# A change to a kernel

A Trainium2 kernel in Tile. Each change is traced through the code before it is run; then its result is given, and at the end why.

## The inputs

From the reference program:

~~~python
D_MODEL = 2048
BATCH = 1
SEQ = 512
DEPTH = 1
DEC_BATCH = 1
DEC_SEQ = 64
PAST_LEN = 1024
CHUNK = 64
GDN_HEADS = 16
GDN_DK = 128
GDN_DV = 128
GDN_WIDTH = GDN_HEADS * GDN_DV
CONV_W = 4
CONV_CH = 2 * GDN_HEADS * GDN_DK + GDN_WIDTH
ATT_HEADS = 16
KV_HEADS = 2
HEAD_DIM = 128
ATT_WIDTH = ATT_HEADS * HEAD_DIM
IDX_HEADS = 16
IDX_DIM = 64
TOPK_MAX = 256
Q_BLOCK = 128
REL_BUCKETS = 32
REL_MAX_DIST = 128
EPS = 1e-6
IN_SIZES = (CONV_CH, GDN_WIDTH, GDN_HEADS, GDN_HEADS,
            ATT_WIDTH, KV_HEADS * HEAD_DIM, KV_HEADS * HEAD_DIM, ATT_WIDTH,
            IDX_HEADS * IDX_DIM, IDX_DIM, IDX_HEADS,
            D_MODEL, D_MODEL)
IN_DIM = sum(IN_SIZES)
kernel_name = 'hybrid_gdn_dsa_stream_step'
_drawn_inputs = setup_inputs
def setup_inputs(seed: int = 0) -> dict:
    key = jax.random.key(seed)
    ks = jax.random.split(key, 24)
    f32 = jnp.float32
    def nrm(k, shape, s):
        return jax.random.normal(k, shape, f32) * s
    dt = jnp.exp(jax.random.uniform(ks[15], (DEPTH, GDN_HEADS), f32, math.log(1e-3), math.log(1e-1)))
    return {
        'x_prompt': nrm(ks[0], (BATCH, SEQ, D_MODEL), 1.0),
        'x_sample': nrm(ks[1], (DEC_BATCH, DEC_SEQ, D_MODEL), 1.0),
        'c_prompt': nrm(ks[2], (BATCH, D_MODEL), 1.0),
        'c_sample': nrm(ks[3], (DEC_BATCH, D_MODEL), 1.0),
        'cache_k': nrm(ks[4], (DEPTH, DEC_BATCH, PAST_LEN, KV_HEADS, HEAD_DIM), 1.0),
        'cache_v': nrm(ks[5], (DEPTH, DEC_BATCH, PAST_LEN, KV_HEADS, HEAD_DIM), 1.0),
        'cache_idx_k': nrm(ks[6], (DEPTH, DEC_BATCH, PAST_LEN, IDX_DIM), 1.0),
        'state_gdn': nrm(ks[7], (DEPTH, DEC_BATCH, GDN_HEADS, GDN_DK, GDN_DV), 0.1),
        'state_conv': nrm(ks[8], (DEPTH, DEC_BATCH, CONV_W - 1, CONV_CH), 1.0),
        'norm_w': 1.0 + nrm(ks[9], (DEPTH, D_MODEL), 0.02),
        'w_ada': nrm(ks[10], (DEPTH, D_MODEL, 3 * D_MODEL), 0.5 * D_MODEL ** -0.5),
        'b_ada': nrm(ks[11], (DEPTH, 3 * D_MODEL), 0.02),
        'w_in': nrm(ks[12], (DEPTH, D_MODEL, IN_DIM), D_MODEL ** -0.5),
        'w_conv': nrm(ks[13], (DEPTH, CONV_W, CONV_CH), CONV_W ** -0.5),
        'a_log': jnp.log(jax.random.uniform(ks[14], (DEPTH, GDN_HEADS), f32, 1.0, 16.0)),
        'dt_bias': dt + jnp.log(-jnp.expm1(-dt)),
        'gdn_norm_w': 1.0 + nrm(ks[16], (DEPTH, GDN_DV), 0.02),
        'w_branch_a': nrm(ks[17], (DEPTH, GDN_WIDTH, D_MODEL), GDN_WIDTH ** -0.5),
        'w_branch_b': nrm(ks[18], (DEPTH, ATT_WIDTH, D_MODEL), ATT_WIDTH ** -0.5),
        'w_out': nrm(ks[19], (DEPTH, D_MODEL, D_MODEL), D_MODEL ** -0.5),
        'rel_bias': nrm(ks[20], (REL_BUCKETS, ATT_HEADS), 0.5),
        'final_norm_w': 1.0 + nrm(ks[21], (D_MODEL,), 0.02),
    }
def setup_inputs(seed=0):
    import zlib
    import numpy as np
    out = dict(_drawn_inputs(seed))
    spreads = {}
    factors = {'cache_k': 6.431,
     'cache_v': 5.317,
     'cache_idx_k': 6.13,
     'gdn_norm_w': 8.0,
     'rel_bias': 7.501,
     'final_norm_w': 2.764}
    for name, (base, spread) in spreads.items():
        noise = np.random.default_rng([zlib.crc32(name.encode()), seed]).standard_normal(out[name].shape)
        drawn = base * np.exp(spread * noise) if base else spread * noise
        out[name] = __import__('jax').numpy.asarray(drawn.astype(out[name].dtype))
    for name, factor in factors.items():
        out[name] = (out[name] * factor).astype(out[name].dtype)
    return out
~~~

## The kernel

This version passes the check below. Parts that the changes do not touch are left out, as marked.

~~~python
import math
from contextlib import ExitStack
import concourse.bass as bass
import concourse.tile as tile
from concourse import mybir
F32 = mybir.dt.float32
F32R = mybir.dt.float32r
I32 = mybir.dt.int32
AF = mybir.ActivationFunctionType
ALU = mybir.AluOpType
AX = mybir.AxisListType
PSUM = bass.MemoryType.PSUM
DRAM = bass.MemoryType.DRAM
D = 2048
KO = 16
TP = 512
TS = 64
T = 576
TX = 579
# ... lines 20 to 42 left out
class Plan:
# ... lines 44 to 46 left out
        self.ready, self.by = {}, {}
# ... lines 48 to 50 left out
        self.held, self.users, self.last, self.banks = {}, {}, {}, {}
# ... lines 52 to 95 left out
    def spawn(self, gen):
        t = Task(gen)
        t.due = self.pe
        self.tasks.append(t)
# ... lines 100 to 142 left out
        self.held[key] = self.held.get(key, 0) + 1
# ... lines 144 to 149 left out
    def use(self, key, task):
        self.users.setdefault(key, []).append(task)
        return task
    def wait(self, *ts):
        while not all(t.done for t in ts):
            yield 200
class Kern(Plan):
# ... lines 157 to 193 left out
    def two(self, g, hi, lo):
        self.A.activation(hi, g, AF.Copy)
        self.V.tensor_tensor(lo, g, hi.bitcast(F32), op=ALU.subtract)
    def add(self, name, srcs, act, epi, pre=None):
        self.stream.append(dict(name=name, srcs=srcs, act=act, epi=epi, pre=pre))
    def win(self, name, c, epi, pre=None, n=128):
        self.add(name, [(self.i["w_in"][0], c, n)], lambda: self.h, epi, pre)
    def load(self, n):
        if n >= len(self.stream):
            return
        d = self.stream[n]
        m = d["m"] = sum(w for _, _, w in d["srcs"])
        raw = d["raw"] = self.wp.tile([128, 2048], F32, tag="wraw", name=f"wraw{n}")
        r3 = raw[:, :KO * m].rearrange("p (k m) -> p k m", m=m)
        at = 0
        for src, c, w in d["srcs"]:
            self.S.dma_start(r3[:, :, at:at + w], src[:, c:c + w].rearrange("(k p) m -> p k m", p=128))
            at += w
    def split(self, n, q, of=4):
# ... lines 213 to 215 left out
        if q == 0:
            d["hi"] = self.wp.tile([128, 2048], F32R, tag="whi", name=f"whi{n}")
            d["lo"] = self.wp.tile([128, 2048], F32R, tag="wlo", name=f"wlo{n}")
        w = KO * d["m"] // of
        s = slice(w * q, w * q + w)
        self.A.activation(d["hi"][:, s], d["raw"][:, s], AF.Copy)
        self.G.tensor_tensor(d["lo"][:, s], d["raw"][:, s], d["hi"][:, s].bitcast(F32), op=ALU.subtract)
    def half(self, n, s, ps, ks, hook=None):
        d = self.stream[n]
        m = d["m"]
        hi = d["hi"][:, :KO * m].rearrange("p (k m) -> p k m", m=m)
        lo = d["lo"][:, :KO * m].rearrange("p (k m) -> p k m", m=m)
# ... lines 228 to 230 left out
        for k in ks:
            for w, x in ((hi, ah), (hi, al), (lo, ah)):
# ... lines 233 to 237 left out
    def run_tile(self, n):
# ... lines 239 to 244 left out
        def hook1(i):
            if i == 10:
                self.load(n + 3)
# ... lines 248 to 251 left out
    def consts(self, ctx):
# ... lines 253 to 261 left out
        self.px = ctx.enter_context(tc.tile_pool(name="px", bufs=2, space=PSUM))
        self.pc = ctx.enter_context(tc.tile_pool(name="pc", bufs=2, space=PSUM))
        self.po = ctx.enter_context(tc.tile_pool(name="po", bufs=1, space=PSUM))
        self.dp = ctx.enter_context(tc.tile_pool(name="dp", bufs=1, space=DRAM))
        dt = self.dp.tile
        self.d_g = dt([16, TX], F32, name="d_g")
        self.d_kT = dt([2, 128, T], F32, name="d_kT")
        self.d_v = dt([T, 256], F32, name="d_v")
        self.d_oa = dt([H, 128, T], F32, name="d_oa")
        self.d_gb = dt([H, 128, T], F32, name="d_gb")
        self.d_t = dt([2, KO, 128, T], F32, name="d_t")
        self.d_ya = dt([KO, 128, T], F32, name="d_ya")
        self.d_F = dt([16, 128, 384], F32, name="d_F")
    def tr(self, name):
        return self.bank(self.px, "tr", 2, name)
    def tp(self, name):
        return self.bank(self.pc, "pc", 2, name)
    def now(self, gen):
        try:
            while True:
                c = next(gen)
                self.pe += c
        except StopIteration as e:
            return e.value
    def rows_load(self, pool, parts, name, q):
        n = sum(p.shape[0] for p in parts)
        r = pool.tile([n, 128], F32, name="rows" + name, bufs=1)
        at = 0
        for p in parts:
            q.dma_start(r[at:at + p.shape[0], :], p)
            at += p.shape[0]
        return r
    def rows_T(self, r, out, scale=None):
        n = r.shape[0]
        ps = self.now(self.tr("rowsps"))
        self.T32(ps[:, :n], r)
        if scale is None:
            self.V.tensor_copy(out, ps[:, :n])
        else:
            self.V.tensor_scalar(out, ps[:, :n], scale, None, op0=ALU.mult)
    def small_vectors(self, pool, rows):
        cp, V, A = self.cp, self.V, self.A
        ra, w0, w1, s0, s1 = rows
        v = cp.tile([128, 65], F32, name="veca")
        self.rows_T(ra, v)
        self.nw, self.bada, self.gnw = v[:, 0:16], v[:, 16:64], v[:, 64:65]
        self.cw = cp.tile([128, 4, 48], F32, name="cw")
        f = self.cw.rearrange("p a b -> p (a b)")
        self.rows_T(w0, f[:, 0:96], 0.5)
        self.rows_T(w1, f[:, 96:192], 0.5)
        self.cst = cp.tile([128, 3, 48], F32, name="cst")
        f = self.cst.rearrange("p a b -> p (a b)")
        self.rows_T(s0, f[:, 0:96])
        self.rows_T(s1, f[:, 96:144])
        self.newc = cp.tile([128, 6, 48], F32, name="newc")
    def c_vectors(self, pool, cr):
        V, A = self.V, self.A
        ct = pool.tile([32, 128], F32, name="ctanh", bufs=1)
        A.activation(ct, cr, AF.Tanh, scale=0.5)
        V.scalar_tensor_tensor(ct, ct, 1.0, cr, op0=ALU.add, op1=ALU.mult)
        V.tensor_scalar(ct, ct, 0.5, None, op0=ALU.mult)
        ps = self.now(self.tr("cps"))
        self.T32(ps[:, :32], ct)
        self.cs = self.cp.tile([128, KO, 2], F32, name="cs")
        V.tensor_copy(self.cs, ps[:, :32].rearrange("p (s k) -> p k s", s=2))
        c4 = pool.tile([128, KO, 4], F32R, name="c4", bufs=1)
        self.two(self.cs, c4[:, :, 0:2], c4[:, :, 2:4])
        return c4
    def start(self, ctx, hctx):
        nc, tc, i, A, V, G, S = self.nc, self.tc, self.i, self.A, self.V, self.G, self.S
        hp = hctx.enter_context(tc.tile_pool(name="hp", bufs=1))
        hh = hp.tile([128, KO, T], F32R, name="hh")
        hl = hp.tile([128, KO, T], F32R, name="hl")
        self.h = (hh, hl)
        self.wp = ctx.enter_context(tc.tile_pool(name="wp", bufs=2, side="right"))
        r = lambda a: a.rearrange("o (n p) -> (o n) p", p=128)
        with tc.tile_pool(name="x0", bufs=2, side="right", reuse_waits="tile") as xp:
            cr = self.rows_load(xp, [r(i["c_prompt"]), r(i["c_sample"])], "c", S)
            order = [(g, w, c) for g in range(4) for w in range(2) for c in range(KO)]
            raws = {}
            def load(n):
# ... lines 343 to 351 stand in the diff
            for t in range(5):
                n = 128 if t < 4 else 64
                x = xp.tile([128, D], F32, name=f"x{t}", bufs=1)
                src = i["x_prompt"][0, 128 * t:128 * t + 128, :] if t < 4 else i["x_sample"][0]
                xs.append((x, src, n))
            w = i["w_conv"].rearrange("o j (n p) -> (o j n) p", p=128)
            s = i["state_conv"].rearrange("l b j (n p) -> (l b j n) p", p=128)
            rows = [self.rows_load(xp, [r(i["norm_w"]), r(i["b_ada"]), i["gdn_norm_w"]], "a", A),
                    self.rows_load(xp, [w[0:96]], "w0", A), self.rows_load(xp, [w[96:192]], "w1", A),
                    self.rows_load(xp, [s[0:96]], "s0", A), self.rows_load(xp, [s[96:144]], "s1", A)]
            A.dma_start(self.tri, i["k_tri"])
            A.dma_start(self.mE, i["k_mask"])
            A.dma_start(self.diag, i["k_diag"])
            ss = xp.tile([128, 5], F32, name="ss", bufs=1)
            V.memset(ss, 1.0)
            s16 = xp.tile([128, 5, 16], F32, name="s16", bufs=1)
            fill, acc, mod = [], {}, {}
            def square(t, q):
                n = 128 if t < 4 else 64
                scr = xp.tile([128, T], F32, tag="ht", name=f"sq{t}{q}")
                a = xs[t][:n, 512 * q:512 * q + 512]
                if t % 2:
                    G.tensor_tensor(scr[:n, :512], a, a, op=ALU.mult)
                else:
                    A.activation(scr[:n, :512], a, AF.Square)
                V.tensor_reduce(s16[:n, t, 4 * q:4 * q + 4], scr[:n, :512].rearrange("p (a b) -> p a b", b=128), axis=AX.X, op=ALU.add)
            def norm():
                for t in range(5):
                    n = 128 if t < 4 else 64
                    V.tensor_reduce(ss[:n, t:t + 1], s16[:n, t, :], axis=AX.X, op=ALU.add)
                V.tensor_scalar(ss, ss, 1.0 / D, EPS, op0=ALU.mult, op1=ALU.add)
                rs = self.rsqrt(xp, ss, [128, 5], "rx")
                for t in range(5):
                    n = 128 if t < 4 else 64
                    V.tensor_scalar(xs[t][:n], xs[t][:n], rs[:n, t:t + 1], None, op0=ALU.mult)
            def fin(g, w):
                row = xp.tile([4, T], F32, tag="ht", name=f"row{g}{w}")
                V.tensor_copy(row[:, :512], acc[w][:4, :])
                def f():
                    ps = self.now(self.tr(f"adaT{g}{w}"))
                    for j in range(4):
                        self.T32(ps[:, 4 * j:4 * j + 4], row[:, 128 * j:128 * j + 128])
                    m = mod[g, w] = xp.tile([128, 4, 2], F32, tag=f"mod{w}", name=f"mod{g}{w}")
                    v = ps[:, 0:16].rearrange("p (a b) -> p a b", b=4)
                    b = self.bada[:, 16 * w + 4 * g:16 * w + 4 * g + 4]
                    V.tensor_tensor(m, v[:, :, 0:2], b.unsqueeze(2).to_broadcast([128, 4, 2]), op=ALU.add)
                    V.tensor_tensor(m, m, v[:, :, 2:4], op=ALU.add)
                    if w:
                        V.scalar_tensor_tensor(m, m, 1.0, self.nw[:, 4 * g:4 * g + 4].unsqueeze(2).to_broadcast([128, 4, 2]),
                                               op0=ALU.add, op1=ALU.mult)
                return f
            def feature(g, j):
                def f():
                    k = 4 * g + j
                    sh, a = mod[g, 0], mod[g, 1]
                    ps, ps2 = self.now(self.bank(self.px, "tr", 2, f"xT{k}", 2))
                    for t in range(4):
                        self.T32(ps[:, 128 * t:128 * t + 128], xs[t][:, 128 * k:128 * k + 128])
                    self.T32(ps2[:, :64], xs[4][:64, 128 * k:128 * k + 128])
                    def f1():
                        h = xp.tile([128, T], F32, tag="ht", name=f"h{k}")
                        V.tensor_scalar(h[:, :TP], ps, a[:, j, 0:1], sh[:, j, 0:1], op0=ALU.mult, op1=ALU.add)
                        V.tensor_scalar(h[:, TP:], ps2[:, :64], a[:, j, 1:2], sh[:, j, 1:2], op0=ALU.mult, op1=ALU.add)
                        def f2():
                            A.activation(hh[:, k, :], h, AF.Copy)
# ... lines 417 to 425 stand in the diff
            pss = [self.pm.tile([128, 512], F32, tag="mm", name=f"mmp{x}") for x in range(3)]
            pss.append(self.po.tile([128, 512], F32, tag="po", name="mmp3"))
            todo = [(t, q) for t in range(5) for q in range(4)]
            late, todo_f, after, budget = [], [], [], 0
# ... lines 430 to 440 stand in the diff
                else:
# ... lines 442 to 448 stand in the diff
                    xs[n // 4] = x
                if todo and n >= 7 + 4 * todo[0][0]:
                    square(*todo.pop(0))
                if n == 10:
                    self.small_vectors(xp, rows)
                if n == 29:
                    norm()
                if n in (20, 26):
                    self.load((n - 20) // 6)
                if 32 <= n < 48 and n % 2 == 0:
                    self.split((n - 32) // 8, (n - 32) // 2 % 4)
                if n == 52:
                    self.load(2)
                if c == 0:
                    acc[w] = self.now(self.tp(f"ada{g}{w}"))
                for j, ww in enumerate((hi, lo)):
                    self.mm(acc[w][:4, :], c4[:, c, :], ww, start=c == 0 and j == 0, stop=c == KO - 1 and j == 1)
                budget = min(budget + 330, 760)
                while n >= 48 and budget > 0 and fill:
                    budget -= 380
                    fill.pop(0)()
                for f in late:
                    f()
                late = []
                if todo_f and n % 3 == 0:
                    todo_f.pop(0)()
                if c == KO - 1:
                    late.append(fin(g, w))
                    if w:
                        for j in range(4):
                            todo_f.append(feature(g, j))
            for f in late:
                f()
            while todo_f or after:
                run_after()
                if todo_f:
                    todo_f.pop(0)()
            for f in fill:
                f()
        return pss
    def misc_epi(self, ps, s):
        sl = slice(288 * s, 288 * s + 288)
        if s == 0:
            self.mT = self.p1.tile([128, T], F32, name="mT", bufs=1)
        self.A.activation(self.mT[:112, sl], ps[:112, :288], AF.Copy)
        self.V.tensor_copy(self.kiT[64:128, sl], ps[:64, :288])
        if s == 1:
            self.misc_task = self.spawn(self.misc())
    def misc(self):
        i, o, p, A, V, G, mT = self.i, self.o, self.p1, self.A, self.V, self.G, self.mT
        cp = self.cp
        yield [mT]
        V.tensor_copy(self.kiT[0:64, 0:T], mT[0:64, :])
        mt = p.tile([128, 5, 112], F32, name="mt", bufs=1)
        G.memset(mt[64:128, 4, :], 0.0)
        pt = yield from self.tr("mtp")
        for t in range(4):
            self.T32(pt[:, 112 * t:112 * t + 112], mT[:112, 128 * t:128 * t + 128])
        V.tensor_copy(mt[:, 0:4, :].rearrange("p a b -> p (a b)"), pt[:, :448])
        pt = yield from self.tr("mtp2")
        self.T32(pt[:64, :112], mT[:112, TP:T])
        V.tensor_copy(mt[:64, 4, :], pt[:64, :112])
        dtb = p.tile([128, 2, 16], F32, name="dtb", bufs=1)
        self.S.dma_start(dtb[:, 0, :], i["dt_bias"].partition_broadcast(128).rearrange("p a b -> p (a b)"))
        self.S.dma_start(dtb[:, 1, :], i["a_log"].partition_broadcast(128).rearrange("p a b -> p (a b)"))
        yield [mt]
        self.S.dma_start(o["new_idx_k_prompt"].rearrange("l b (t p) c -> p (l b t) c", p=128), mt[:, 0:4, 0:64])
        self.S.dma_start(o["new_idx_k_sample"].rearrange("l b p c -> p (l b) c"), mt[:64, 4:5, 0:64])
        V.tensor_scalar(self.wi, mt[:, 0:4, 64:80], 1.0 / 32, None, op0=ALU.mult)
        v = mt[:64, 4, 64:80].rearrange("p (a b) -> p a b", b=2)
        for s in range(2):
            V.tensor_scalar(self.wis[64 * s:64 * s + 64, :], v[:, :, s], 1.0 / 32, None, op0=ALU.mult)
        sh = [128, 5, 16]
        beta = self.beta
        A.activation(beta, mt[:, :, 80:96], AF.Tanh, scale=0.5)
        V.tensor_scalar(beta, beta, 0.5, 0.5, op0=ALU.mult, op1=ALU.add)
        yield [dtb]
        ea = p.tile([128, 16], F32, name="ea", bufs=1)
        A.activation(ea, dtb[:, 1, :], AF.Exp)
        x = p.tile(sh, F32, name="sx", bufs=1)
        V.tensor_tensor(x, mt[:, :, 96:112], dtb[:, 0, :].unsqueeze(1).to_broadcast(sh), op=ALU.add)
        e = p.tile(sh, F32, name="se", bufs=1)
        nx = p.tile(sh, F32, name="snx", bufs=1)
        V.tensor_scalar(nx, x, -1.0, None, op0=ALU.mult)
        V.tensor_tensor(e, x, nx, op=ALU.min)
        yield [e]
        A.activation(e, e, AF.Exp)
        yield [e]
        u = p.tile(sh, F32, name="su", bufs=1)
        V.tensor_scalar(u, e, 1.0, None, op0=ALU.add)
        ln = p.tile(sh, F32, name="sln", bufs=1)
        yield [u]
        A.activation(ln, u, AF.Ln)
        z = p.tile(sh, F32, name="sz", bufs=1)
        yield [ln]
        V.tensor_scalar(u, u, -1.0, None, op0=ALU.add)
        V.tensor_scalar(z, u, 0.0, None, op0=ALU.is_equal)
        V.tensor_tensor(u, u, z, op=ALU.add)
        V.reciprocal(u, u)
        V.tensor_tensor(u, u, ln, op=ALU.mult)
        V.tensor_tensor(u, u, z, op=ALU.add)
        V.tensor_tensor(e, e, u, op=ALU.mult)
        V.scalar_tensor_tensor(x, x, 0.0, e, op0=ALU.max, op1=ALU.add)
        g = p.tile(sh, F32, name="g", bufs=1)
        V.scalar_tensor_tensor(g, x, -1.0, ea.unsqueeze(1).to_broadcast(sh), op0=ALU.mult, op1=ALU.mult)
        yield [g]
        gc = self.gc
        gl = p.tile(sh, F32, name="gl", bufs=1)
        for j, dst in ((0, gc), (1, gl)):
            pt = yield from self.tr(f"gcp{j}")
            for t in range(5):
                self.mm(pt[:, 16 * t:16 * t + 16], self.tri[:, j, :], g[:, t, :])
            V.tensor_copy(dst.rearrange("p a b -> p (a b)"), pt[:, :80])
        yield [gl]
        gr = p.tile([16, TX], F32, name="gr", bufs=1)
        G.memset(gr[:, TP:TP + 3], 0.0)
        pt = yield from self.tr("grp")
        for t in range(4):
            self.mm(pt[:16, 128 * t:128 * t + 128], g[:, t, :], self.tri[:, 0, :])
        V.tensor_copy(gr[:, :TP], pt[:16, :])
# ... lines 569 to 577 left out
    def cache_idx(self):
# ... lines 579 to 584 left out
        for g in range(2):
# ... lines 586 to 588 left out
            self.V.tensor_copy(self.kiT[:, T + 512 * g:T + 512 * g + 512], pt)
            yield None
    def kv_epi(self, which, n):
        def epi(ps, s):
            if s == 0:
                self.room("kvT", 2)
                self.kvT[which, n] = self.p1.tile([128, T], F32, tag="kvT", name=f"kvT{which}{n}")
# ... lines 596 to 600 left out
    def kv(self, which, n, kT):
# ... lines 602 to 614 left out
        self.T32(pt[:64, :128], kT[:, TP:T])
        V.tensor_copy(tok[:64, 4, 128 * n:128 * n + 128], pt[:64, :128])
        yield [tok]
        if n == 1:
            if which == "v":
                self.S.dma_start(self.d_v[0:TP].rearrange("(t p) c -> p t c", p=128), tok[:, 0:4, :])
                self.S.dma_start(self.d_v[TP:T], tok[:64, 4, :])
            self.S.dma_start(o[f"new_{which}_prompt"].rearrange("l b (t p) n c -> p (l b t) (n c)", p=128), tok[:, 0:4, :])
            self.S.dma_start(o[f"new_{which}_sample"].rearrange("l b p n c -> p (l b) (n c)"), tok[:64, 4:5, :])
    def qi_epi(self, m):
        def epi(ps, s):
# ... lines 626 to 630 left out
            else:
# ... lines 632 to 636 left out
                self.score_tasks.append(self.use("qi", self.spawn(self.score(m, self.qi, qs))))
        return epi
    def score(self, m, qi, qs):
# ... lines 640 to 646 left out
        for s in range(2):
            R = slice(64 * s, 64 * s + 64)
            for t in (3, 2, 1):
                nk = 128 * t + 128
                units.append((qi[R, 128 * t:128 * t + 128], self.kiT[R, :nk], nk, accs[t],
                              self.wi[:, t, 2 * m + s:2 * m + s + 1], m == 0 and s == 0))
        for a, b, at in ((T, T + 512, 0), (T + 512, T + 1024, 512), (TP, T, 1024)):
            units.append((qs, self.kiT[:, a:b], b - a, acs[:, at:at + b - a], self.wis[:, m:m + 1], m == 0))
        yield [qi, qs]
        last = []
        for n, (q, k, w, acc, sc, first) in enumerate(units):
# ... lines 658 to 667 left out
            last.append(r)
# ... lines 669 to 826 left out
    def front_q(self, st):
# ... lines 828 to 830 left out
        sq = p.tile([128, TX], F32, tag="th", name=f"sq{h}", bufs=1)
        A.activation(sq, Q, AF.Square)
# ... lines 833 to 835 left out
        yield [sq]
        pss = yield from self.tp(f"pss{h}")
        for t in range(5):
            a, n = (128 * t, 128) if t < 4 else (515, 64)
            self.mm(pss[:n, t:t + 1], sq[:, a:a + n], self.ones)
# ... lines 841 to 914 left out
    def scan(self, st):
# ... lines 916 to 963 left out
        for t in range(5):
            n = 128 if t < 4 else 64
            scr = p.tile([128, 128], F32, tag="scr", name=f"scr{h}{t}", bufs=1)
            A.activation(scr[:n], ot[:n, t, :], AF.Square, accum_out=os[:n, t:t + 1])
# ... lines 968 to 979 left out
        oT = p.tile([128, T], F32, tag="oT", name=f"oT{h}", bufs=1)
# ... lines 981 to 1041 left out
    def kv_load(self, n):
        i, p, S = self.i, self.p3, self.S
        KT = p.tile([128, T], F32, tag="KT", name=f"KT{n}", bufs=1)
# ... lines 1045 to 1047 left out
        S.dma_start(V[:64, 12, :], self.d_v[TP:T, 128 * n:128 * n + 128])
# ... lines 1049 to 1117 left out
    def attend_sample(self, m):
# ... lines 1119 to 1121 left out
        at = [self.att[2 * m], self.att[2 * m + 1]]
# ... lines 1123 to 1129 left out
        for g, (k, n, n0) in enumerate(((KC[:, 0:512], 512, 512), (KC[:, 512:1024], 512, 384), (KT[:, TP:T], 64, 0))):
# ... lines 1131 to 1196 left out
    def zb_epi(self, h):
        def epi(ps, s):
            p, a = self.p3, self.att[h]
            if s == 0:
                a["zt"] = p.tile([128, T], F32, tag="zt", name=f"zt{h}", bufs=4)
            self.silu2(p, ps, s, a["zt"], f"b{h}")
            if s == 1:
# ... lines 1204 to 1207 left out
                a["gb"] = p.tile([128, T], F32, tag="gb", name=f"gb{h}", bufs=3)
                a["task"] = self.spawn(self.attend(a))
        return epi
    def gate_epi(self, b, j):
        def epi(ps, s):
            if s == 0:
                self.room(self.gpool(), 2)
                self.gth = self.gpool().tile([128, T], F32, tag="gth", name=f"gth{b}{j}")
# ... lines 1216 to 1223 left out
    def gate_vectors(self):
        V, G, p, i = self.V, self.G, self.p4, self.i
        chunks = [(g, kc) for g in range(4) for kc in range(4)]
        raws = {}
        def load(n):
            if n < 16:
                g, kc = chunks[n]
                col = 4096 + 512 * g
                raws[n] = p.tile([128, 2048], F32, tag="gada", name=f"gada{n}", bufs=2)
                self.S.dma_start(raws[n].rearrange("p (k m) -> p k m", m=512),
                                 i["w_ada"][0, kc * 512:(kc + 1) * 512, col:col + 512].rearrange("(k p) m -> p k m", p=128))
        load(0)
        load(1)
        for n, (g, kc) in enumerate(chunks):
            if kc == 0:
                acc = [p.tile([128, 512], F32, tag=f"gacc{s}", name=f"gacc{s}{g}") for s in range(2)]
            yield [raws[n]]
            for k in range(4):
                for s in range(2):
                    w = raws[n][:, 512 * k:512 * k + 512]
# ... lines 1244 to 1249 left out
            load(n + 2)
# ... lines 1251 to 1259 left out
    def za_epi(self, h):
        def epi(ps, s):
            p = self.p5
            if s == 0:
                self.room("za", 1)
                self.oa = p.tile([128, T], F32, tag="oa", name=f"oa{h}")
                self.S.dma_start(self.oa, self.d_oa[h])
                self.zt = p.tile([128, T], F32, tag="zt5", name=f"zta{h}", bufs=1)
# ... lines 1268 to 1276 left out
    def ya_pre(self, j):
        def pre():
            self.room("br", 2)
            self.ta = self.p6.tile([128, T], F32, tag="oa", name=f"ta{j}")
# ... lines 1281 to 1290 left out
    def load_gb(self):
        for h in range(H):
            t = self.p6.tile([128, T], F32, tag="gbl", name=f"gbl{h}")
# ... lines 1294 to 1297 left out
    def yb_pre(self, j):
        def pre():
# ... lines 1300 to 1303 left out
            self.tb = self.p6.tile([128, T], F32, tag="oa", name=f"tb{j}")
            self.S.dma_start(self.tb, self.d_t[1, j])
            self.yl = self.p6.tile([128, T], F32, tag="gbl", name=f"yl{j}")
# ... lines 1307 to 1325 left out
    def wo_epi(self, j):
        def epi(ps, s):
            A, p = self.A, self.p8
            if s == 0:
                self.room("og", 2)
                self.og = p.tile([128, T], F32, tag="og", name=f"og{j}")
# ... lines 1332 to 1337 left out
    def out_cols(self, j, g):
# ... lines 1339 to 1349 left out
        for t in range(5):
            n = 128 if t < 4 else 64
            scr = p.tile([128, 128], F32, tag="fscr", name=f"fscr{j}{t}")
            A.activation(scr[:n], x[:n, t, c], AF.Square, accum_out=self.sq[:n, t, j:j + 1])
    def finish(self):
        V, A, G, p, o, x = self.V, self.A, self.G, self.p8, self.o, self.x
        ss = p.tile([128, 5], F32, name="ssf", bufs=1)
        V.tensor_reduce(ss, self.sq, axis=AX.X, op=ALU.add)
# ... lines 1358 to 1432 left out
    def open_ga(self):
# ... lines 1434 to 1436 left out
        self.ga = [p.tile([128, KO, T], F32R, name=f"ga{s}") for s in range(2)]
        self.c5, self.p5 = self.pool("p5", side="left")
    def open_branch(self):
# ... lines 1440 to 1444 left out
        self.gb = [p.tile([128, KO, T], F32R, name=f"gb{s}") for s in range(2)]
        self.gb_task = self.spawn(self.load_gb())
        self.ya_pre(0)()
    def close_ga(self):
        self.cga.close()
        self.cmg, p = self.pool("mp", bufs=1)
        self.mg = [p.tile([128, KO, T], F32R, name=f"mg{s}") for s in range(2)]
    def open_final(self):
# ... lines 1453 to 1462 left out
        self.sq = p.tile([128, 5, KO], F32, name="sqf", bufs=1)
        self.V.memset(self.sq[64:128, 4, :], 1.0)
    def run(self):
        tc = self.tc
        with ExitStack() as ctx:
# ... lines 1468 to 1487 left out
            self.kiT = p.tile([128, T + PAST], F32, name="kiT", bufs=1)
            self.qss = []
            for b in range(2):
                q = p.tile([128, 128], F32, name=f"qss{b}", bufs=1)
                self.G.memset(q, 0.0)
                self.qss.append(q)
            self.cache_task = self.spawn(self.cache_idx())
            self.split(2, 0, 1)
            self.load(3)
# ... lines 1497 to 1499 left out
            self.load(4)
# ... lines 1501 to 1511 left out
    same = (t[:, None] // 64) == (t[None, :] // 64)
# ... lines 1513 to 1557 left out
~~~

## The check

Each version is built for the chip and then run in the instruction-level simulator with its race detector on. The run must end, and the outputs must be finite and agree with the reference within bounds. A version can fail by a data race, a semaphore race, a deadlock, NaN or inf, wrong values, a read of memory that it has not written, or a refusal by the build. The simulator fills memory that was never written with NaN and refuses most reads of bytes that still belong to an earlier tile. Tile gives a tile its slot at its first write; tiles of one tag take their slots in the order in which the code first writes them, while other ready work may be reordered; a deadlock over slots is found when the kernel is built. The race detector takes semaphore waits and drains, with what follows from them, as order. Queue order serves between TensorE's matmuls and transposes, except in the row-tile case below; on another engine it does not order a compute instruction's write after an earlier compute instruction's read, whatever the distance. It also counts as data races, when nothing orders them, two engines on one PSUM bank and 32-partition quadrant, reads included; two matmuls from different row tiles of one tiling mode into one bank and quadrant; and two Pool instructions in which different Q7 cores both read or both write the same 16 partitions, the cores being counted from each operand's start partition. A wait on an engine's compute instruction covers its earlier compute instructions. Most reads of SBUF or PSUM bytes last written under another tensor's name are refused, padding included.

## Change 1, to the kernel above

~~~diff
--- before.py
+++ after.py
@@ -343,9 +343,9 @@
                 if n < len(order):
                     g, w, c = order[n]
                     col = 2048 * w + 512 * g
-                    raws[n] = xp.tile([128, 512], F32, tag="ada", name=f"wa{n}", bufs=8)
+                    raws[n] = xp.tile([128, 512], F32, tag="ada", name=f"wa{n}", bufs=6)
                     S.dma_start(raws[n], i["w_ada"][0, 128 * c:128 * c + 128, col:col + 512])
-            for n in range(8):
+            for n in range(6):
                 load(n)
             c4 = self.c_vectors(xp, cr)
             xs = []
@@ -417,9 +417,9 @@
                             def f3():
                                 V.tensor_tensor(hl[:, k, :], h, hh[:, k, :].bitcast(F32), op=ALU.subtract)
                                 fill.extend(product(x, k) for x in range(4))
-                            after.append(f3)
-                        after.append(f2)
-                    after.append(f1)
+                            after.append((1, f3))
+                        after.append((1, f2))
+                    after.append((0, f1))
                 return f
             def product(x, k):
                 return lambda: self.half(x // 2, x % 2, pss[x], [k])
@@ -430,11 +430,14 @@
             def run_after():
                 now = list(after)
                 after.clear()
-                for f in now:
-                    f()
+                for d, f in now:
+                    if d:
+                        after.append((d - 1, f))
+                    else:
+                        f()
             for n, (g, w, c) in enumerate(order):
-                hi = xp.tile([128, 512], F32R, tag="adah", name=f"wah{n}", bufs=3)
-                lo = xp.tile([128, 512], F32R, tag="adal", name=f"wal{n}", bufs=3)
+                hi = xp.tile([128, 512], F32R, tag="adah", name=f"wah{n}", bufs=4)
+                lo = xp.tile([128, 512], F32R, tag="adal", name=f"wal{n}", bufs=4)
                 raw = raws.pop(n)
                 if n % 8 == 7:
                     V.tensor_copy(hi, raw)
@@ -442,7 +445,7 @@
                     A.activation(hi, raw, AF.Copy)
                 (G if n % 4 == 1 else V).tensor_tensor(lo, raw, hi.bitcast(F32), op=ALU.subtract)
                 run_after()
-                load(n + 8)
+                load(n + 6)
                 if n % 4 == 0 and n < 20:
                     x, src, m = xs[n // 4]
                     S.dma_start(x[:m], src)
~~~

### Trace

1. The hunks, in order.
 - Hunk 1: tag `ada` in `xp` goes from 8 to 6 buffers, and the prologue becomes `for n in range(6)`.
 - Hunk 2: `after` now holds pairs. f1 is queued with delay 0, f2 and f3 with delay 1. This touches the life of the `h` tiles (tag `ht`, pool default 2).
 - Hunk 3: `run_after` re-queues an entry while its delay is above 0. Tags `adah` and `adal` go from 3 to 4 buffers.
 - Hunk 4: `load(n + 8)` becomes `load(n + 6)`.

2. Space. A [128, 512] fp32 tile is 2048 bytes per partition. `ada` shrinks by 2 × 2048 = 4096 bytes. `adah` and `adal` grow by one tile each, 4096 bytes together. The net is 0, so the pool's total is unchanged.

3. Ring of raw loads. The prologue loads 0..5.
 - Trip 0 pops raw 0, traces both of its readers (`A.activation(hi, raw, ...)` and the subtract), then `load(6)` takes slot 0.
 - Trip 60 pops raw 60, which trip 54 loaded, and loads 66.
 - Trip 122 asks for 128, and `if n < len(order)` stops it. Trip 127 pops raw 127, loaded at trip 121.
 - No KeyError arises. Each refill is traced after the last reader of the slot it takes, so the sync DMA waits on work already traced and no cycle forms there.

4. Ring of `hi` and `lo`. Tile n takes slot n mod 4, and the readers of n-4 (the subtract and two matmuls) are traced in trip n-4.
 - Can a Vector write land on an unordered Vector read? At n = 7, `V.tensor_copy(hi, raw)` reuses the slot of hi 3, which the Vector subtract of trip 3 read. With 3 buffers the earlier tenant was hi 4, whose subtract was also on Vector.
 - Queue order would not count for this write after read. The release of a tile depends on all its accessors, the subtract among them, and the new tile's first write takes its slot from that release. The wait therefore comes from the slot and not from distance.
 - The Pool subtracts at n = 1, 5, 9 now always write `lo` slot 1. Every operand starts at partition 0, so each core keeps its own 16 partitions. Between two such writes stand the matmul's read and its wait.

5. Timing of the feature chain. Suppose feature k is popped at trip n, after `run_after`.
 - Trip n+1: f1 writes `h`, and (1, f2) is queued. Trip n+2 turns it into (0, f2).
 - Trip n+3: f2 reads `h` into `hh` and queues (1, f3). Trip n+4 decrements it.
 - Trip n+5: f3 reads `h` for the last time. Before the change, f3 ran at n+3.

6. Do two `ht` slots hold in the main loop?
 - Group 0: w = 1 ends at n = 31, so pops are at 33, 36, 39, 42. The lives are 34–38, 37–41, 40–44, 43–47. At most two overlap, and the third `h` (trip 40) comes after the first one's end at 38. The row of (1,0) is written late in trip 47, after `run_after` has run the last f3.
 - Group 1: pops at 66, 69, 72, 75 give lives 67–71, 70–74, 73–77, 76–80. Row (2,0) is written at 79. It takes the slot of the tile that ended at 77, beside the live 76–80 tile, and its transposes are traced in trip 80.
 - Group 2: pops at 96, 99, 102, 105; the last life is 106–110, and the row comes at 111.
 - The squares run at trips 7 to 26, before any feature, and are unaltered. The count holds exactly.

7. The drain loop after trip 127 is different, because `while todo_f or after` pops one feature each pass.
 - Pass 1: pop 12. Pass 2: f1(12), pop 13. Pass 3: f1(13), pop 14.
 - Pass 4: f2(12), then f1(14), pop 15.
 - Pass 5: f2(13), f1(15).
 - Pass 6: f3(12), f2(14). Pass 7: f3(13), f2(15). Pass 8: f3(14). Pass 9: f3(15).
 
 So h14 is first written in pass 4, while the last reader of h12 is traced only in pass 6. Three tiles overlap in code order on two slots. Before the change, f3(12) was traced just ahead of f1(14).

8. Does step 7 close a cycle?
 - h14's write waits for h12's release, which needs f1(12), f2(12) and f3(12). f3(12) is `V.tensor_tensor(hl[:, k, :], h, hh[:, k, :].bitcast(F32), ...)`. It needs h12 and f2(12), which is traced before f1(14).
 - Even if `hh` were tracked as a whole, the only `hh` writers ahead of f3(12) are f2(13) and earlier, and none reads h14.
 - h15 waits for h13, hence for f3(13). At worst that needs f2(14), hence h14, hence f3(12). The chain ends there, since f2(15) is traced after f3(13).
 - On TensorE, the transposes of feature 15 need the two `tr` banks that f1(14) reads. Neither f3(12) nor f3(13) needs those transposes. The last groups of products enter `fill` only at their own f3, and those taken by `for f in fill` are traced after everything.
 - First writes of one tag keep code order. f3(12) is no first write of an `ht` tile, so it may be scheduled ahead of the blocked f1(14). The graph has no cycle. The slots cost a stall on f1(14).
 - Whether the kernel's own wrapper pins order on the Vector queue lies in left-out lines, so nothing is taken from it.

9. Is every f3 run and every product issued? The loop goes on while `after` holds delayed entries, so pass 9 runs f3(15). Then `for f in fill: f()` issues what remains. `fill` is extended by f3 in order k = 0, 1, ..., 15, so the accumulation order in `pss` is as before. Fills are taken only from n = 48. Group 0 is complete by 47, and no product is traced before its `hl` and `hh` slices are written.

10. Types. Each appended item is a pair, and `for d, f in now` unpacks pairs. The append inside f1 happens after `after.clear()`, so it is kept. The names f2 and f3 are local to each feature's closure, so k and h stay right. In the feature chain `mod` tiles are read in f1 only, whose trip is unchanged, and the same goes for the PSUM reads of `ps` and `ps2`.

11. Weighing. The loads, splits and space close with exact counts. The riskiest new access is the first write of h14 in the drain, traced ahead of h12's last read. It is closed by f3(12), which depends only on h12 and `hh[:, 12]` and can be scheduled first. If something unseen fixed Vector order, the failure would be a deadlock at build. The forecast is a pass, with deadlock as the runner-up.

Verdict before the run: it passes the check (chance of passing: 70 in 100).

### Result

The version deadlocked.

~~~text
DeadlockException: Deadlock detected!
Tile wraw4_1814 (needed by I-1815, InstDMACopy from kernel.py::36) is waiting for a slot of tag 'wraw' of pool 'wp' (bufs=2); all of that tag's slots are held by wraw2_813, wraw3_1804.
Tile xT15_0_1718 (needed by I-1720, InstMatmult from kernel.py::180) is waiting for a slot of tag 'tr' of pool 'px' (bufs=2); all of that tag's slots are held by xT14_0_1707, xT14_1_1708.
Tile h14_1715 (needed by I-1716, InstTensorScalarPtr from kernel.py::36) is waiting for a slot of tag 'ht' of pool 'x0' (bufs=2); all of that tag's slots are held by h12_1694, h13_1704.
If the tiles on a line above must be live at the same time, raise bufs= for their tag or give some of them another tag.
  line 1557, in kernel: with tile.TileContext(nc) as tc:
~~~

## Trying a fix

Step 7 counted this overlap: `h14` is first written before `f3(12)` is traced, so `h12` and `h13` hold both `ht` slots, as the message says. Step 8's escape, scheduling `f3(12)` first, did not happen. The `xT15_0` and `wraw4` lines likely follow from that block.

~~~diff
--- before.py
+++ after.py
@@ -485,5 +485,5 @@
             while todo_f or after:
                 run_after()
-                if todo_f:
+                if todo_f and len(after) < 2:
                     todo_f.pop(0)()
             for f in fill:
~~~

Each feature in flight has exactly one entry in `after`, so the drain admits at most two and `ht` needs two slots. Features 12 and 13 start in passes 1 and 2, and 14 in pass 6 behind `f3(12)`. `f1(14)` comes in pass 7 behind `f3(13)`; 15 starts there too. Every pop follows the `f1` that frees the `tr` banks. Delays, rings and space stay as changed. The remaining risk is a second fault in the new rings that the deadlock hid. Chance of passing: 89 in 100.

The patched version passed the check.

The run confirms that capping `after` at two entries removes the deadlock, and shows no second fault in the simulator; the patched version was not run on a chip. It cures the fault: `f3(12)` is traced in pass 6 and `f1(14)` in pass 7. Delays and rings stay, but no third feature starts while two are in flight, and the drain takes twelve passes. The new buffer counts were never tested alone.

## Why change 1 failed

A new tile of a full tag waits for the release of an earlier one, and the release needs every reader. Here that reader, `V.tensor_tensor(hl[:, k, :], h, ...)`, is traced later than the blocked write and is issued on the same engine. The scheduler evidently did not place it first; likely the order is kept per engine. The message gives the blocked Vector write the source line `kernel.py::36`, which lies in left-out lines, so the printed code does not show whether the kernel's own wrapper or the scheduler kept that order.

Before the change nothing limited the drain either. Immediate queueing alone put f3(12) ahead of f1(14) within pass 4.

On a chip. The build stops while the instructions are being ordered, so no program exists and nothing reaches a chip.

The trace in hindsight. Step 8 went wrong. Step 7 had the passes right but stopped at three overlapping tiles; h15, written in pass 5, makes four before f3(12). Step 8 dismissed the overlap with "it may be scheduled ahead of the blocked f1(14)". It treated only data and slot edges as binding and assumed that a later Vector read would be lifted over a blocked Vector write. The check says that other ready work may be reordered, which does not promise that a release traced later is reached.

The printed code showed the danger: both instructions are on `V`, with the write in pass 4 and the releasing read in pass 6.

Step 11 named the right place but repeated that `f3(12)` "can be scheduled first", which the run refutes, and ranked deadlock second. Of the deciding steps, 5, 6 and 7 hold: the delays, the main-loop lives and the nine drain passes. The patched version changes only the drain that step 7 counted.

To carry over. When a change delays the last read of a rotating tile, count the live tiles in code order in the drain loop as well as in the main loop. If a tile's first write is traced before the read that frees its slot, on the same engine, and that engine's order is kept, expect a slot deadlock and do not rely on the scheduler to lift the read. A read on another engine is no safer if it waits, directly or through other work, for the blocked write.
